# A change to a kernel

A Trainium2 kernel in Tile for eight cores. Each change is traced through the code before it is run; then its result is given, and at the end why.

## The inputs

From the reference program:

~~~python
D_MODEL = 2048
BATCH = 1
SEQ = 256
DEPTH = 2
N_META = 16
EPS = 1e-6
ATT_HEADS = 8
QK_NOPE = 128
QK_ROPE = 64
V_DIM = 128
Q_LORA = 512
KV_LORA = 256
ROPE_THETA = 10000.0
Q_BLOCK = 128
ATT_WIDTH = ATT_HEADS * V_DIM
SSM_GROUP = 16
SSM_WIDTH = D_MODEL - ATT_WIDTH
SSM_GROUPS = SSM_WIDTH // SSM_GROUP
SSM_STATE = 64
DT_MIN = 1e-3
DT_MAX = 1e-1
MIX_WIDTH = ATT_WIDTH + SSM_WIDTH
IN_COLS = Q_LORA + KV_LORA + QK_ROPE + SSM_WIDTH
D_FF = 5632
N_EXPERTS = 8
TOP_K = 2
D_FF_EXPERT = 1408
N_DENSE = (DEPTH + 1) // 2
N_MOE = DEPTH // 2
kernel_name = "hybrid_mla_s5_moe_encoder"
F32 = jnp.float32
~~~

The reference program's inputs, by name, type and shape, before any split over the cores:

~~~text
x: bfloat16 [1, 256, 2048]
meta_tokens: bfloat16 [16, 2048]
mix_norm: bfloat16 [2, 2048]
w_in: bfloat16 [2, 2048, 1856]
q_norm: bfloat16 [2, 512]
w_uq: bfloat16 [2, 512, 1536]
kv_norm: bfloat16 [2, 256]
w_ukv: bfloat16 [2, 256, 2048]
ssm_lambda_re: bfloat16 [2, 2, 64, 64]
ssm_lambda_im: bfloat16 [2, 2, 64, 64]
ssm_log_step: bfloat16 [2, 2, 64]
ssm_b_re: bfloat16 [2, 2, 64, 64, 16]
ssm_b_im: bfloat16 [2, 2, 64, 64, 16]
ssm_c_re: bfloat16 [2, 2, 64, 16, 64]
ssm_c_im: bfloat16 [2, 2, 64, 16, 64]
ssm_d: bfloat16 [2, 1024]
ssm_w_glu: bfloat16 [2, 1024, 1024]
attn_out_norm: bfloat16 [2, 1024]
ssm_out_norm: bfloat16 [2, 1024]
w_out: bfloat16 [2, 2048, 2048]
ffn_norm: bfloat16 [2, 2048]
dense_w_gate: bfloat16 [1, 2048, 5632]
dense_w_up: bfloat16 [1, 2048, 5632]
dense_w_down: bfloat16 [1, 5632, 2048]
moe_router: bfloat16 [1, 2048, 8]
moe_w_gate: bfloat16 [1, 8, 2048, 1408]
moe_w_up: bfloat16 [1, 8, 2048, 1408]
moe_w_down: bfloat16 [1, 8, 1408, 2048]
final_norm: bfloat16 [2048]
~~~

## The kernel

This version passes the check below. Parts that the changes do not touch are left out, as marked.

~~~python
import math
import numpy as np
from concourse import mybir
import concourse.bass as bass
F16 = mybir.dt.float16
BF = mybir.dt.bfloat16
F32 = mybir.dt.float32
U16 = mybir.dt.uint16
ALU = mybir.AluOpType
AF = mybir.ActivationFunctionType
AX = mybir.AxisListType
L = 272
META = 16
EPS = 1e-6
G8 = [list(range(8))]
R1, R2, R3, S, P = 0, 45056, 90112, 114688, 136960
MAGIC = 12582912.0
TWO_PI = 6.283185
def input_shard_spec():
    c8 = ("core_a", "core_b", "hbm")
    return {
        "w_uq": (None, None, c8),
# ... lines 23 to 43 left out
def _rope_consts():
    inv = 10000.0 ** (-np.arange(0, 64, 2, dtype=np.float64) / 64)
    ang = inv[:, None] * np.arange(L, dtype=np.float64)[None, :]
    c, s = np.cos(ang), np.sin(ang)
    cs = np.concatenate([c, c, s, s], 0)
    cd = np.concatenate([c, c, c, c], 0)
    sd = np.concatenate([s, s, s, s], 0)
    return cs, cd, sd
def kernel(tc, ins, outs):
    nc = tc.nc
    out = outs[0]
    V, A, PE, GP, SP = nc.vector, nc.scalar, nc.tensor, nc.gpsimd, nc.sync
# ... lines 56 to 62 left out
    NT = np.stack([nE, nE, nF, nF]).reshape(1, -1).repeat(128, 0)
    NM = np.stack([nE, nF]).reshape(1, -1).repeat(128, 0)
# ... lines 65 to 70 left out
    c4 = np.concatenate([(kk_[:, None] < kk_[None, :]).astype(np.float16), np.ones((128, 128), np.float16), np.tile(kk_[None, :].astype(np.float16), (128, 1))], 1)
    d_c4 = nc.inline_tensor(c4, name="k_c4")
    d_c3 = nc.inline_tensor(c3, name="k_c3")
    d_c1 = nc.inline_tensor(c1, name="k_c1")
    d_c2 = nc.inline_tensor(c2, name="k_c2")
    rows = np.arange(832)
# ... lines 77 to 85 left out
        for dup in range(2):
            sel[40 + j, dup * 64 + j] = 1
    for j in range(32):
        for dup in range(2):
# ... lines 90 to 92 left out
    with tc.manual_schedule(engines={mybir.EngineType.SP, mybir.EngineType.PE, mybir.EngineType.DVE, mybir.EngineType.Activation, mybir.EngineType.Pool}), tc.sbuf_pool(name="main", bufs=1) as pool, tc.psum_pool(name="ps", bufs=8) as pp:
        cnt = [0]
        def T(off, shape, dt, name):
            cnt[0] += 1
            return pool.tile(list(shape), dt, offset=off, name=f"{name}_{cnt[0]}", tag=f"{name}_{cnt[0]}")
        def PS():
            cnt[0] += 1
            return pp.tile([128, 512], F32, name="ps", tag="ps")
        def mm(o, l, r, st, sp):
            PE.matmul(o, lhsT=l, rhs=r, start=st, stop=sp)
        def warm(n):
            if not n:
                return
            wps = PS()
            for _ in range(n):
                mm(wps[:, :], I16[:], I16[:].unsqueeze(1).to_broadcast([128, 4, 128]), True, True)
        def xchg(dst, src, repeat=None, rearrange=None):
            with tc.collective(replica_groups=G8, shared_outs=[dst], sems=1) as cc:
                (recv,) = cc.sems
                inc = cc.remote_dma_broadcast_einops(dst.bitcast(U16), src.bitcast(U16), remote_sem=recv, repeat=repeat, rearrange=rearrange)
                cc.wait_inc(recv, inc, acquire=[dst])
        gdump = nc.dram_tensor("gdump", [16, 4], F16, kind="Internal")
        gcnt = [0]
        def gate(t):
            g = gcnt[0]
            gcnt[0] += 1
            SP.dma_start(out=gdump[g:g + 1, 0:2], in_=t)
        pof = [P + 57184]
        def small(shape, dt, name):
            n = int(np.prod(shape[1:])) * (4 if dt == F32 else 2)
            t = T(pof[0], shape, dt, name)
            pof[0] += (n + 31) // 32 * 32
            assert pof[0] <= 196608 - 512
            return t
        C2 = small([128, 4 + 64 + 32 + 35 + 10], F32, "c2")
        C1 = T(P, [128, 400], F32, "c1")
        SP.dma_start(out=C1[:], in_=d_c1[:, :])
        lamt = T(R3 + 14336, [32, 2, 2, 64], BF, "lamt")
        ldt = small([128, 32], BF, "ldt")
        gm0 = small([128, 16], F32, "gm0")
        gb = T(R3 + 14592, [16, 128], BF, "gb")
        XS = R2 + 28672
        xt = [T(XS + 4096 * j, [128, 2048], BF, "xt") for j in range(3)]
        SP.dma_start(out=xt[0][0:16, :], in_=ins["meta_tokens"][:, :])
        SP.dma_start(out=xt[0][16:128, :], in_=ins["x"][0, 0:112, :])
        SP.dma_start(out=xt[1][:, :], in_=ins["x"][0, 112:240, :])
        SP.dma_start(out=xt[2][0:16, :], in_=ins["x"][0, 240:256, :])
        xq = T(R3 + 23040, [128, 256], BF, "xq")
        SP.dma_start(out=xq[:], in_=ins["x"][0, 240:256, :].rearrange("t (c f) -> (t c) f", c=8))
        for i, nm in enumerate(("ssm_lambda_re", "ssm_lambda_im")):
            for dup in range(2):
                A.dma_start(out=lamt[:, i, dup, :], in_=ins[nm].rearrange("l d g p -> (l d g) p"))
        A.dma_start(out=C2[:], in_=d_c2[:, :])
        A.dma_start(out=ldt[:], in_=ins["ssm_log_step"].rearrange("l d g -> (l d g)").unsqueeze(0).to_broadcast([128, 32]))
        A.dma_start(out=gb[:], in_=ins["mix_norm"][0].rearrange("(k p) -> k p", p=128))
        PH = C2[:, 0:4]
        NT4 = C2[:, 4:68].rearrange("p (tj d) -> p tj d", d=2)
        NM2 = C2[:, 68:100].rearrange("p (tj d) -> p tj d", d=2)
        RJ = C2[:, 100:135]
        SGN = C2[:, 135:136]
        HPI = C2[:, 136:137]
        MHALF = C2[:, 137:145]
        ident = C1[:, 0:128]
        CS = C1[:, 128:400]
        C3 = T(P + 1600, [128, 544], F32, "c3")
        COSD, SIND = C3[:, 0:272], C3[:, 272:544]
# ... lines 159 to 161 left out
        I16 = T(P + 4288, [128, 128], F16, "i16")
        IBF = T(P + 4544, [128, 128], BF, "ibf")
        V.tensor_copy(IBF[:], ident)
        V.tensor_copy(I16[:], ident)
        H = T(P + 4800, [128, 2, L], F32, "h")
        smw = {}
        def load_win(l, part):
            w = smw.setdefault(l, {})
            if part == 0:
                w["win"] = T(S, [128, 16, 232], BF, "win")
            wi = ins["w_in"][l].rearrange("(k p) f -> p k f", p=128)
            for h in range(2):
                ks = slice(8 * h, 8 * h + 8)
                if part == 0:
                    SP.dma_start(out=w["win"][:, ks, 0:104], in_=wi[:, ks, bass.ds(pid * 104, 104)])
                else:
                    SP.dma_start(out=w["win"][:, ks, 104:232], in_=wi[:, ks, bass.ds(pid * 128 + 832, 128)])
        def load_small(l):
            w = smw.setdefault(l, {})
            w["wq"] = T(S + 17664, [128, 5, 256], BF, "wq")
            w["wkv"] = T(S + 20224, [128, 4, 256], BF, "wkv")
            GP.memset(w["wq"][:, 4, :], 0.0)
            GP.memset(w["wkv"][:, 0, :], 0.0)
            GP.memset(w["wkv"][:, 3, :], 0.0)
            q = ins["w_uq"][l]
            SP.dma_start(out=w["wq"][0:104, 0:4, 0:192], in_=q[0:416, :].rearrange("(s p) f -> p s f", p=104))
            SP.dma_start(out=w["wq"][0:96, 4, 0:192], in_=q[416:512, :])
            kv = ins["w_ukv"][l]
            SP.dma_start(out=w["wkv"][96:104, 0, :], in_=kv[0:8, :])
            SP.dma_start(out=w["wkv"][0:104, 1:3, :], in_=kv[8:216, :].rearrange("(s p) f -> p s f", p=104))
            SP.dma_start(out=w["wkv"][0:40, 3, :], in_=kv[216:256, :])
        def load_glu(l):
            w = smw[l]
            w["wglu"] = T(S + 15616, [128, 8, 128], BF, "wglu")
            SP.dma_start(out=w["wglu"][:], in_=ins["ssm_w_glu"][l].rearrange("(k p) f -> p k f", p=128))
            w["wout"] = T(S + 7424, [128, 16, 256], BF, "wout")
            for h in range(4):
                SP.dma_start(out=w["wout"][:, 4 * h:4 * h + 4, :], in_=ins["w_out"][l, 512 * h:512 * h + 512].rearrange("(k p) f -> p k f", p=128))
        rawt = [None] * 4
        def load_raw(i):
            nm = ("ssm_b_re", "ssm_b_im", "ssm_c_re", "ssm_c_im")[i]
            off = P + 36832 + 4096 * i if i < 2 else R3 + 14848 + 4096 * (i - 2)
            if i < 2:
                t = T(off, [32, 2, 1024], BF, "raw")
                for dup in range(2):
                    SP.dma_start(out=t[:, dup, :], in_=ins[nm].rearrange("l d g a b -> (l d g) (a b)"))
            else:
                t = T(off, [32, 16, 2, 64], BF, "raw")
                for dup in range(2):
                    SP.dma_start(out=t[:, :, dup, :], in_=ins[nm].rearrange("l d g a b -> (l d g) a b"))
            rawt[i] = t
        gsc = nc.dram_tensor("gsc", [2, 832], BF, kind="Internal")
        onebb = T(P + 45728 + 1024, [2, 64], BF, "oneb")
        V.memset(onebb[:], 1.0)
        SP.dma_start(out=gsc[:, 0:512], in_=ins["q_norm"][:, :])
        SP.dma_start(out=gsc[:, 512:768], in_=ins["kv_norm"][:, :])
        SP.dma_start(out=gsc[:, 768:832], in_=onebb[:])
# ... lines 219 to 225 left out
        def load_w0(k0, k1):
            for k in range(k0, k1):
                ksl = slice(128 * k, 128 * k + 128)
                SP.dma_start(out=W0[k // 8][:, k % 8, 0:704], in_=ins["dense_w_gate"][0, ksl, :])
                SP.dma_start(out=W0[k // 8][:, k % 8, 768:1408], in_=ins["dense_w_up"][0, ksl, 0:640])
        def load_w0_tail():
            for h in range(2):
                SP.dma_start(out=W0[h][:, :, 704:768], in_=ins["dense_w_up"][0, 1024 * h:1024 * h + 1024, 640:704].rearrange("(k p) f -> p k f", p=128))
# ... lines 234 to 239 left out
        def load_prm():
            for l in range(2):
                SP.dma_start(out=prm_b[0:104, l, 0:1], in_=gsc[l, bass.ds(pid * 104, 104)].unsqueeze(1))
        def load_prm2():
            for l in range(2):
                SP.dma_start(out=prm_b[:, l, 1:2], in_=ins["attn_out_norm"][l].unsqueeze(1))
                SP.dma_start(out=prm_b[:, l, 2:3], in_=ins["ssm_out_norm"][l].unsqueeze(1))
                SP.dma_start(out=prm_b[:, l, 3:5], in_=ins["ffn_norm"][l].rearrange("(k p) -> p k", p=128))
                SP.dma_start(out=prm_b[:, l, 5:7], in_=ins["mix_norm"][l, bass.ds(pid * 256, 256)].rearrange("(k p) -> p k", p=128))
                SP.dma_start(out=dtT[:, l, :], in_=ins["ssm_d"][l].rearrange("(g c) -> c g", c=16))
        onec = small([128, 4], BF, "onec")
        GP.memset(onec[:, 0:1], 1.0 / 2048)
        GP.memset(onec[:, 1:2], 1.0 / 1024)
        xo = [T(R2 + 23040 + 512 * j, [128, 256], BF, "xo") for j in range(3)]
        selb = T(P + 50176, [104, 256], F16, "selb")
        self_ = T(P + 45728, [104, 256], F32, "self")
        e8 = small([128, 8], F32, "e8")
        SP.dma_start(out=mkf[0:104, :], in_=d_mk[bass.ds(pid * 104, 104), :])
        load_small(0)
        load_prm()
        SP.dma_start(out=C3[:], in_=d_c3[:, :])
        SP.dma_start(out=self_[:], in_=d_sel[:, :])
        load_w0(0, 4)
        def load_rest0():
            SP.dma_start(out=xo[0][0:16, :], in_=ins["meta_tokens"][:, bass.ds(pid * 256, 256)])
            SP.dma_start(out=xo[0][16:128, :], in_=ins["x"][0, 0:112, bass.ds(pid * 256, 256)])
            SP.dma_start(out=xo[1][:, :], in_=ins["x"][0, 112:240, bass.ds(pid * 256, 256)])
            SP.dma_start(out=xo[2][0:16, :], in_=ins["x"][0, 240:256, bass.ds(pid * 256, 256)])
            load_glu(0)
            SP.dma_start(out=wr[:], in_=ins["moe_router"][0, bass.ds(pid * 256, 256), :].rearrange("(k p) e -> p k e", p=128))
            SP.dma_start(out=e8[:], in_=d_e8[bass.ds(pid * 128, 128), :])
            load_prm2()
            load_w0(4, 16)
            load_w0_tail()
        lamT = small([128, 2, 32], F32, "lamT")
        RAW = T(R2 + 24576, [128, 4, 16, 32], F16, "RAW")
        dtv = small([128, 32], F32, "dtv")
        def ssm_lam():
            ps = PS()
            for i in range(2):
                mm(ps[:, 32 * i:32 * i + 32], lamt[:, i].rearrange("r a b -> r (a b)"), IBF[0:32, 0:32], True, True)
            mm(ps[:, 64:80], gb[:], IBF[0:16, 0:16], True, True)
            V.tensor_copy(lamT[:].rearrange("p a b -> p (a b)"), ps[:, 0:64])
            V.tensor_copy(gm0[:], ps[:, 64:80])
            A.activation(out=dtv[:], in_=ldt[:], func=AF.Exp)
        def ssm_raw(i):
            ps = PS()
            for c in range(16):
                if i < 2:
                    src = rawt[i][:].rearrange("r u (p c) -> r c (u p)", c=16)[:, c, :]
                else:
                    src = rawt[i][:, c].rearrange("r u p -> r (u p)")
                mm(ps[:, 32 * c:32 * c + 32], src, IBF[0:32, 0:32], True, True)
            A.copy(RAW[:, i].rearrange("p c r -> p (c r)"), ps[:])
        def build_ssm(l, B0, B):
            sl = slice(16 * l, 16 * l + 16)
            n = [0]
            def sm():
                n[0] += 64
                assert n[0] <= 1536
                return T(B0 + n[0] - 64, [128, 16], F32, "bs")
            def tt(o, a, b, op):
                V.tensor_tensor(out=o, in0=a, in1=b, op=op)
            def fl2(t):
                return t.rearrange("p a b -> p (a b)")
            ZA = B0 + 1536
# ... lines 306 to 310 left out
            def nfrac(o, a, t):
                V.tensor_scalar(out=t, in0=a, scalar1=MAGIC, scalar2=None, op0=ALU.add)
                V.scalar_tensor_tensor(out=o, in0=t, scalar=MAGIC, in1=a, op0=ALU.subtract, op1=ALU.subtract)
# ... lines 314 to 330 left out
            tt(t3[:], li, li, ALU.mult)
            tt(den[:], den[:], t3[:], ALU.add)
            V.reciprocal(out=den[:], in_=den[:])
            er, e8r = sm(), sm()
            sn, csn, ab = sm(), sm(), sm()
            V.scalar_tensor_tensor(out=ab[:], in0=fr[:], scalar=-1.0, in1=fr[:], op0=ALU.mult, op1=ALU.max)
            yield
            A.activation(out=er[:], in_=rdt[:], func=AF.Exp)
            A.activation(out=e8r[:], in_=rdt[:], func=AF.Exp, scale=8.0)
            A.activation(out=mag[:], in_=mag[:], func=AF.Exp)
            A.activation(out=trn[:], in_=tcy[:], func=AF.Sin, scale=-TWO_PI)
            A.activation(out=sn[:], in_=fr[:], func=AF.Sin, scale=TWO_PI)
            A.activation(out=csn[:], in_=ab[:], func=AF.Sin, scale=-TWO_PI, bias=HPI)
            yield
            COS = T(P + 15776, [128, 16, 35], F32, "COS")
            SIN = T(P + 18016, [128, 16, 35], F32, "SIN")
            D0 = T(P + 20256, [128, 16, 35], F32, "D0")
            rcy = COS
            RE = GP if l else V
            RE.tensor_tensor(out=rcy[:], in0=f8[:].unsqueeze(2).to_broadcast([128, 16, 35]), in1=RJ.unsqueeze(1).to_broadcast([128, 16, 35]), op=ALU.mult)
            if l:
                GP.tensor_scalar(out=SIN[:], in0=rcy[:], scalar1=MAGIC, scalar2=None, op0=ALU.add)
                GP.tensor_scalar(out=SIN[:], in0=SIN[:], scalar1=MAGIC, scalar2=None, op0=ALU.subtract)
                GP.tensor_tensor(out=rcy[:], in0=SIN[:], in1=rcy[:], op=ALU.subtract)
            else:
                nfrac(rcy[:], rcy[:], SIN[:])
            tt(tT[:].rearrange("p (e u) j g -> p e u (j g)", e=2), trn[:].rearrange("p (e u) m -> p e u m", e=2), mag[:].unsqueeze(2).to_broadcast([128, 2, 2, 128]), ALU.mult)
            GP.tensor_copy(D0[:], e8r[:].unsqueeze(2).to_broadcast([128, 16, 35]))
            GP.memset(D0[:, :, 0:1], 0.0)
            yield
            Bre, Bim, Cre, Cim = (RAW[:, i, :, sl] for i in range(4))
            sh = [128, 8, 16, 16]
            def pterm(o, ta, xa):
                tt(o, tT[:, ta].unsqueeze(2).to_broadcast(sh), xa.unsqueeze(1).to_broadcast(sh), ALU.mult)
            EG = T(ZA, [128, 8, 16, 16], F16, "EG")
            tmpb = T(ZA + 4096, [128, 8, 16, 16], F16, "tmpb")
            ET = T(P + 22496, [128, 16, 128], F16, "ET")
            Fm = T(P + 26592, [128, 8, 16, 16], F16, "Fm")
            F2 = T(P + 30688, [128, 128, 16], F16, "F2")
            M = T(P + 34784, [128, 8, 128], F16, "M")
            pterm(EG[:], 0, Bre)
            pterm(tmpb[:], 1, Bim)
            tt(EG[:], EG[:], tmpb[:], ALU.add)
            yield
            A.activation(out=SIN[:], in_=rcy[:], func=AF.Sin, scale=SGN)
            V.scalar_tensor_tensor(out=COS[:], in0=rcy[:], scalar=-1.0, in1=rcy[:], op0=ALU.mult, op1=ALU.max)
            A.activation(out=COS[:], in_=COS[:], func=AF.Sin, scale=-TWO_PI, bias=HPI)
            EGf = EG[:].rearrange("p s c g -> p (s c) g")
            for q in range(4):
                ps = PS()
                for j in range(4):
                    mm(ps[:, 128 * j:128 * j + 128], EGf[:, :, 4 * q + j], I16[:], True, True)
                A.copy(fl2(ET[:, 4 * q:4 * q + 4]), ps[:])
            B.update(COS=COS, SIN=SIN, D0=D0, ET=ET, M=M)
            yield
            SE = GP
            def st(o, a, b, op):
                SE.tensor_tensor(out=o, in0=a, in1=b, op=op)
            nr, ni, sre, sim = sm(), sm(), sm(), sm()
            st(nr[:], er[:], csn[:], ALU.mult)
            SE.tensor_scalar(out=nr[:], in0=nr[:], scalar1=-1.0, scalar2=None, op0=ALU.add)
            st(ni[:], er[:], sn[:], ALU.mult)
            st(sre[:], nr[:], lr, ALU.mult)
            st(t3[:], ni[:], li, ALU.mult)
            st(sre[:], sre[:], t3[:], ALU.add)
            st(sre[:], sre[:], den[:], ALU.mult)
            st(sim[:], ni[:], lr, ALU.mult)
            st(t3[:], nr[:], li, ALU.mult)
            st(sim[:], sim[:], t3[:], ALU.subtract)
            st(sim[:], sim[:], den[:], ALU.mult)
            c_a = T(B0 + 12288, [128, 16, 16], F16, "cre")
            c_b = T(B0 + 12800, [128, 16, 16], F16, "cim")
            x1 = T(B0 + 11264, [128, 16, 16], F32, "x1")
            x2 = T(B0 + 13312, [128, 16, 16], F32, "x2")
            bc = lambda a: a.unsqueeze(1).to_broadcast([128, 16, 16])
            st(x1[:], Cre, bc(sre[:]), ALU.mult)
            st(x2[:], Cim, bc(sim[:]), ALU.mult)
            st(c_a[:], x1[:], x2[:], ALU.subtract)
            st(x1[:], Cre, bc(sim[:]), ALU.mult)
            st(x2[:], Cim, bc(sre[:]), ALU.mult)
            st(c_b[:], x1[:], x2[:], ALU.add)
            yield
            GP.tensor_tensor(out=tmpb[:], in0=tT[:, 3].unsqueeze(2).to_broadcast(sh), in1=c_b[:].unsqueeze(1).to_broadcast(sh), op=ALU.mult)
            pterm(Fm[:], 2, c_a[:])
            tt(Fm[:], Fm[:], tmpb[:], ALU.add)
            yield
            Bst = T(B0 + 13312, [128, 16, 16], F16, "bst")
            V.tensor_copy(Bst[0:64], Bre[0:64])
            V.tensor_copy(Bst[64:128], Bim[64:128])
            Ff = Fm[:].rearrange("p s c g -> p (s c) g")
            Fl = Fm[:].rearrange("p s c g -> p (s c g)")
            F2l = F2[:].rearrange("p a g -> p (a g)")
            KC = T(ZA, [16, 8, 240], F16, "KC")
            td = T(B0 + 13824, [16, 8, 16], F32, "td")
            tt(td[:], ident[0:16, 0:16].unsqueeze(1).to_broadcast([16, 8, 16]), dtT[:, l, :].unsqueeze(2).to_broadcast([16, 8, 16]), ALU.mult)
            for q in range(4):
                ps = PS()
                for j in range(2):
                    g = 2 * q + j
                    o = ps[0:16, 240 * j:240 * j + 240]
                    PE.matmul(o[:, 112:240], lhsT=Bst[:, :, g], rhs=Ff[:, :, g], start=True, stop=False, skip_group_check=True)
                    PE.matmul(o[:, 0:128], lhsT=Bst[:, :, 8 + g], rhs=Ff[:, :, 8 + g], start=False, stop=True, skip_group_check=True)
                p2 = ps[0:16, 0:480].rearrange("p (j c) -> p j c", j=2)
                A.copy(KC[:, 2 * q:2 * q + 2, :], p2)
                V.tensor_tensor(out=KC[:, 2 * q:2 * q + 2, 112:128], in0=p2[:, :, 112:128], in1=td[:, 2 * q:2 * q + 2, :], op=ALU.add)
            for s in range(8):
                SP.dma_start(out=M[16 * s:16 * s + 16, :, :], in_=KC[:, :, (7 - s) * 16:(7 - s) * 16 + 128])
            yield
            for q in range(4):
                ps = PS()
                mm(ps[0:64, :], I16[:, 64:128], Fl[:, 512 * q:512 * q + 512], True, True)
                mm(ps[64:128, :], I16[:, 0:64], Fl[:, 512 * q:512 * q + 512], True, True)
                A.copy(F2l[:, 512 * q:512 * q + 512], ps[:])
            B.update(F=Ff, F2=F2)
            yield
        def rs_tok(ms_src, n, name):
            r = T(misc(n * 4), [128, n], F32, name)
            V.tensor_scalar(out=r[:], in0=ms_src, scalar1=EPS, scalar2=None, op0=ALU.add)
            GP.tensor_tensor(out=r[:], in0=r[:], in1=MHALF[:, 0:n], op=ALU.pow)
            return r
        mof = [0]
        def misc(nbytes):
            nb = (nbytes + 31) // 32 * 32
            if mof[0] + nb > 1024:
                mof[0] = 0
            o = P + 50688 + mof[0]
            mof[0] += nb
            return o
        def rows_of(dst, cols, tts, doff, scale=None):
            diag = T(doff, [128, len(tts), 128], F32, "diag")
            V.tensor_tensor(out=diag[:], in0=ident.unsqueeze(1).to_broadcast([128, len(tts), 128]), in1=cols.unsqueeze(2).to_broadcast([128, len(tts), 128]), op=ALU.mult)
            ps = PS()
            w = tts[-1][1] - tts[0][0]
            for j, (a, b) in enumerate(tts):
                a0 = a - tts[0][0]
                mm(ps[:, a0:a0 + b - a], ones[0:b - a, :], diag[0:b - a, j, 0:b - a], True, True)
            A.copy(dst, ps[:, 0:w])
            return ps
        def part_ss(sqs, col, tts, base):
            ps = PS()
            for j, (a, b) in enumerate(tts):
                for i, s in enumerate(sqs):
                    mm(ps[0:b - a, j:j + 1], s[:, a - base:b - base], col, i == 0, i == len(sqs) - 1)
            return ps
        T0 = [(0, 128), (128, 256), (256, 272)]
        T1 = [(16, 144), (144, 272)]
        warm(7)
        ssm_lam()
        B = {}
        bgen = build_ssm(0, R3, B)
        XT = T(P + 6976, [128, 16, L], BF, "xt0")
        win0 = smw[0]["win"]
        wg32 = T(R2 + 12288, [128, 16, 104], F32, "wg32")
        whi = T(R2 + 5312, [128, 16, 104], F16, "whi")
        wlo = T(R2 + 8640, [128, 16, 104], F16, "wlo")
        wu0 = T(R2 + 40960, [128, 16, 128], F16, "wu0")
        def xtr(k0, k1):
            for k in range(k0, k1):
                ps = PS()
                for j, (a, b) in enumerate(T0):
                    mm(ps[:, a:b], xt[j][0:b - a, 128 * k:128 * k + 128], IBF[0:b - a, 0:b - a], True, True)
                if k < 4 or k % 2 == 0:
                    V.tensor_copy(XT[:, k, :], ps[:, 0:L])
                else:
                    A.copy(XT[:, k, :], ps[:, 0:L])
        ss0 = small([128, 3], F32, "ss0")
        GP.memset(ss0[:], 0.0)
        junk = T(R2 + 18944, [128, 2048], BF, "junk")
        sq8 = T(R3 + 23552, [128, 1], F32, "sq8")
        sel8 = T(R3 + 23616, [128, 16], F32, "sel8")
        def ssq(j):
            a, b = T0[j]
            if j == 2:
                A.activation(out=junk[:, 0:256], in_=xq[:], func=AF.Square, scale=2048.0 ** -0.5, accum_out=sq8[:])
                return
            A.activation(out=junk[0:b - a, :], in_=xt[j][0:b - a, :], func=AF.Square, scale=2048.0 ** -0.5, accum_out=ss0[0:b - a, j:j + 1])
        def wfold(h):
            ks = slice(8 * h, 8 * h + 8)
            gbc = lambda n: gm0[:, ks].unsqueeze(2).to_broadcast([128, 8, n])
            E_ = V if h else GP
            E_.tensor_tensor(out=wg32[:, ks], in0=win0[:, ks, 0:104], in1=gbc(104), op=ALU.mult)
            A.copy(whi[:, ks], wg32[:, ks])
        def ufold(h):
            ks = slice(8 * h, 8 * h + 8)
            gbc = lambda n: gm0[:, ks].unsqueeze(2).to_broadcast([128, 8, n])
            GP.tensor_tensor(out=wu0[:, ks], in0=win0[:, ks, 104:232], in1=gbc(128), op=ALU.mult)
        def wfold2(h):
            ks = slice(8 * h, 8 * h + 8)
            V.tensor_tensor(out=wlo[:, ks], in0=wg32[:, ks], in1=whi[:, ks], op=ALU.subtract)
        ssq(0)
        ssq(1)
        ssq(2)
        V.tensor_reduce(out=sel8[:], in_=ident.rearrange("p (t c) -> p t c", c=8), axis=AX.X, op=ALU.add)
        xtr(0, 16)
        ps = PS()
        mm(ps[0:16, 0:1], sel8[:], sq8[:], True, True)
        V.tensor_copy(ss0[0:16, 2:3], ps[0:16, 0:1])
        wfold(0)
        rh0t = rs_tok(ss0[:], 3, "rh0")
        wfold(1)
        wfold2(0)
        wfold2(1)
        for i in range(4):
            ssm_raw(i)
        warm(3)
        ufold(0)
        ufold(1)
        def prep0():
            V.tensor_copy(mkb[0:104, :], mkf[0:104, :])
            V.tensor_copy(prm[:, :, 0:1], prm_b[:, :, 0:1])
        def own_h():
            for m in range(2):
                ps = PS()
                for j, (a, b) in enumerate(T0):
                    mm(ps[:, a:b], xo[j][0:b - a, 128 * m:128 * m + 128], IBF[0:b - a, 0:b - a], True, True)
                A.copy(H[:, m, :], ps[:, 0:L])
        def send_A(l, gcol, q0, tts, hsq):
            w = L - q0
            n3 = len(tts)
            mA = T(P + 56064, [128, 2 * w + 2 * n3], F16, "mA")
            if n3 == 3:
                GP.memset(mA[:, 2 * w:], 0.0)
            for g in range(2):
                V.tensor_scalar(out=mA[:, g * w:(g + 1) * w], in0=H[:, g, q0:L], scalar1=prm[:, l, gcol + g:gcol + g + 1], scalar2=None, op0=ALU.mult)
            A.activation(out=hsq[:], in_=H[:, :, q0:L], func=AF.Square)
            ps = part_ss([hsq[:, 0], hsq[:, 1]], onec[:, 0:1], tts, q0)
            mv = mA[:, 2 * w:].bitcast(F32)
            for j, (a, b) in enumerate(tts):
                V.tensor_copy(mv[0:b - a, j:j + 1], ps[0:b - a, j:j + 1])
            XG = T(P + 6976, [128, 8, 2 * w + 2 * n3], F16, "XG")
            xchg(XG[:], mA[:], repeat="R p f -> S p R f")
            warm(10)
            ms = T(misc(12), [128, n3], F32, "msA")
            V.tensor_reduce(out=ms[:], in_=XG[:, :, 2 * w:].bitcast(F32).rearrange("p r c -> p c r"), axis=AX.X, op=ALU.add)
            r = rs_tok(ms[:], n3, "rA")
            return XG, r
        def mixer(l, get_x, rh, B, TA, W, loads, hooks):
# ... lines 568 to 572 left out
            XO = P + 6976
            nh = 1 if l else 2
            CW = nh * L
# ... lines 576 to 612 left out
            CG = T(P + 36832, [128, 8, L + 12], F16, "CG") if l else T(R2 + 28672, [128, 8, CW + 12], F16, "CG")
# ... lines 614 to 618 left out
            def ssm():
# ... lines 620 to 632 left out
                U = T(TA + 2592, [128, 8, 34], F16, "U")
# ... lines 634 to 655 left out
                    V.tensor_tensor(out=tA[:], in0=p1[:, 0:L].rearrange("p (g k) -> p g k", g=8), in1=B["COS"][:, ds, 1:35], op=ALU.mult)
                    V.tensor_tensor(out=tB[:], in0=p2[:, 0:L].rearrange("p (g k) -> p g k", g=8), in1=B["SIN"][:, ds, 1:35], op=ALU.mult)
                    V.tensor_tensor(out=v[:, ds, 1:35], in0=tA[:], in1=tB[:], op=ALU.add)
                    V.tensor_tensor_scan(out=fl(Gs[:, ds]), data0=fl(B["D0"][:, ds]), data1=fl(v[:, ds]), initial=0.0, op0=ALU.mult, op1=ALU.add)
# ... lines 660 to 693 left out
                GG = T(P + 41376, [128, 8, nq], F16, "GG")
                xchg(GG[:], mG[:], repeat="R p f -> S p R f")
                loads(1, GG[0:1, 0, 0:2])
                yield (g2, GG)
            def att():
                V.tensor_scalar(out=W["wq"][0:104, :, 192:224], in0=W["wq"][0:104, :, 160:192], scalar1=-1.0, scalar2=None, op0=ALU.mult)
# ... lines 700 to 702 left out
                msc = T(misc(24), [128, 6], F32, "msc")
                V.tensor_reduce(out=msc[:], in_=CG[:, :, CW:].bitcast(F32).rearrange("p r c -> p c r"), axis=AX.X, op=ALU.add)
                rc = rs_tok(msc[:], 6, "rc")
                rkv = rc[:, 0:3]
                Rk = T(TA + 15840, [128, L], F32, "Rk")
                rows_of(Rk[:], rkv, T0, TA + 19104)
                yield
                qn = T(XO, [128, nq], F32, "qn")
                qr = T(XO + 1088, [128, nq], F32, "qr")
# ... lines 712 to 724 left out
                V.tensor_tensor(out=kn[:], in0=psk[:, 0:L], in1=Rk[:], op=ALU.mult)
                yield
                psq, psr = PS(), PS()
                for o, c0 in ((psr, 128), (psq, 0)):
# ... lines 729 to 731 left out
                V.tensor_tensor(out=qr[:], in0=psr[:, 0:nq], in1=CS[:, q0:L], op=ALU.mult)
                A.copy(qn[:], psq[:, 0:nq])
                sc = 192.0 ** -0.5
                srq = T(misc(12), [128, 3], F32, "srq")
                V.tensor_scalar(out=srq[:], in0=rc[:, 3:6], scalar1=sc, scalar2=None, op0=ALU.mult)
                Vv = T(XO + 4352, [128, 3, 128], F16, "Vv")
                psv = PS()
                for j, (a, b) in enumerate(T0):
                    for s in range(4):
                        mm(psv[0:b - a, 128 * j:128 * j + 128], CG[0:104, 4 + s, a:b], W["wkv"][0:104, s, 128:256], s == 0, s == 3)
                for j, (a, b) in enumerate(T0):
                    A.activation(out=Vv[0:b - a, j, :], in_=psv[0:b - a, 128 * j:128 * j + 128], func=AF.Copy, scale=rkv[0:b - a, j:j + 1])
                yield
                Pm = T(XO + 5120, [128, 3, L], F16, "Pm")
                PT = T(XO + 6752, [128, 3, nq], F16, "PT")
# ... lines 747 to 785 left out
                OG = T(P + 36832, [128, 8, nq + 2 * n3], F16, "OG")
                xchg(OG[:], mO[:], repeat="R p f -> S p R f")
                yield OG
            gs, ga = ssm(), att()
            next(gs)
            hk("postU")
            next(ga)
            hk("att0")
            next(ga)
            next(gs)
            next(ga)
            hk("att1")
            g2, GG = next(gs)
            next(ga)
            OG = next(ga)
            def glu():
# ... lines 802 to 804 left out
                th = T(TA + 22272, [128, nq], F32, "th")
                A.activation(out=th[:], in_=psg[:, 0:nq], func=AF.Tanh, scale=0.5)
                V.scalar_tensor_tensor(out=g2[:], in0=th[:], scalar=1.0, in1=g2[:], op0=ALU.add, op1=ALU.mult)
                mS = T(P + 52832, [128, nq + 2 * n3], F16, "mS")
                GP.memset(mS[:, nq:], 0.0)
# ... lines 810 to 816 left out
                SG = T(P + 45728, [128, 8, nq + 2 * n3], F16, "SG")
# ... lines 818 to 820 left out
            SG = glu()
            def omm(pw, buf, kb0, m):
                for k in range(8):
                    mm(pw[m][:, 0:nq], W["wout"][:, kb0 + k, 128 * m:128 * m + 128], buf[:, k, 0:nq], k == 0, k == 7)
            def orow(buf, ro):
                ms = T(misc(12), [128, n3], F32, "ms")
                V.tensor_reduce(out=ms[:], in_=buf[:, :, nq:].bitcast(F32).rearrange("p r c -> p c r"), axis=AX.X, op=ALU.add)
                r = rs_tok(ms[:], n3, "rs")
                R = T(ro, [128, nq], F32, "R")
                rows_of(R[:], r[:], tq, TA + 19104)
                return R
            def oadd(pw, R, m):
                t = T(TA + 3136 + 1088 * m, [128, nq], F32, "wo")
                V.tensor_tensor(out=t[:], in0=pw[m][:, 0:nq], in1=R[:], op=ALU.mult)
                V.tensor_tensor(out=H[:, m, q0:L], in0=H[:, m, q0:L], in1=t[:], op=ALU.add)
# ... lines 836 to 838 left out
            RO = orow(OG, TA + 16928)
# ... lines 840 to 843 left out
            RS = orow(SG, TA + 18016)
            oadd(pz, RS, 0)
            oadd(pz, RS, 1)
        def glu_hid(pg, pu, R, R05, n, hid_out, i, base, rows=128):
            a = T(base, [128, n], F32, "ga")
            b = T(base + 1088, [128, n], F32, "gb")
            t = T(base + 2176 + 1088 * (i % 2), [128, n], F32, "gt")
            V.tensor_tensor(out=a[0:rows], in0=pg, in1=R[0:rows], op=ALU.mult)
            V.tensor_tensor(out=b[0:rows], in0=pu, in1=R05[0:rows], op=ALU.mult)
            A.activation(out=t[0:rows], in_=a[0:rows], func=AF.Tanh, scale=0.5)
            V.scalar_tensor_tensor(out=t[0:rows], in0=t[0:rows], scalar=1.0, in1=a[0:rows], op0=ALU.add, op1=ALU.mult)
            V.tensor_tensor(out=hid_out, in0=t[0:rows], in1=b[0:rows], op=ALU.mult)
        def loads0(step, t):
            if step == 0:
                gate(t)
                load_rest0()
        def rows0():
            prep0()
            next(bgen)
            next(bgen)
        def postC0():
            next(bgen)
        def postU0():
            next(bgen)
            next(bgen)
        def att0():
            next(bgen)
        def att1():
            for _ in bgen:
                pass
            V.tensor_copy(prm[:, :, 1:8], prm_b[:, :, 1:8])
            own_h()
        mixer(0, lambda k: XT[:, k, :], lambda: rh0t[:], B, R2, smw[0], loads0, {"rows": rows0, "postC": postC0, "postU": postU0, "att0": att0, "att1": att1})
        hsq = T(R2 + 23360, [128, 2, L], BF, "hsq")
        XG, rA = send_A(0, 3, 0, T0, hsq)
        gate(XG[0:1, 0, 0:2])
        DD = T(R3, [128, 6, 2048], BF, "DD")
        for k in range(6):
            n = 128 if k < 5 else 64
            if n == 64:
                GP.memset(DD[64:128, k, :], 0.0)
            SP.dma_start(out=DD[0:n, k, :], in_=ins["dense_w_down"][0, 128 * k:128 * k + n, :])
        load_win(1, 0)
# ... lines 887 to 889 left out
        MG = [T(R2 + 22528 * i, [128, 8, 1408], BF, "MG") for i in range(2)]
        MU = [T(R1 + 22528 * i, [128, 8, 1408], BF, "MU") for i in range(2)]
        def load_moe(t, nm, k0, k1):
            for k in range(k0, k1):
                SP.dma_start(out=t[k // 8][:, k % 8, :], in_=ins[nm][0, 0, 128 * k:128 * k + 128, :])
        B1 = {}
        bgen = build_ssm(1, R2 + 28672, B1)
        RF = T(P + 49024, [128, L], F32, "RF")
# ... lines 898 to 900 left out
        GP.memset(hid[64:128, 5, :], 0.0)
        next(bgen)
        next(bgen)
        wsel = lambda k: (W0[k // 8], k % 8)
        xk = lambda k: XG[:, k // 2, (k % 2) * L:(k % 2 + 1) * L]
        for f in range(5):
            pg, pu = PS(), PS()
            for o, w in ((pg, 0), (pu, 768)):
                for k in range(16):
                    t, kk = wsel(k)
                    mm(o[:, 0:L], t[:, kk, w + 128 * f:w + 128 * f + 128], xk(k), k == 0, k == 15)
            glu_hid(pg[:, 0:L], pu[:, 0:L], RF, RF, L, hid[:, f, :], f, P + 51712)
            if f < 4:
                next(bgen)
            if f == 2:
                next(bgen)
        pg = PS()
        for k in range(16):
            t, kk = wsel(k)
            mm(pg[:, 0:L], t[:, kk, 640:768], xk(k), k == 0, k == 15)
        glu_hid(pg[0:64, 0:L], pg[64:128, 0:L], RF, RF, L, hid[0:64, 5, :], 5, P + 51712, rows=64)
        src = [T(P + 6976 + 4352 * g, [128, 8, L], F16, "a2s") for g in range(2)]
        dst = [T(P + 36832 + 4352 * g, [128, 8, L], F16, "a2d") for g in range(2)]
# ... lines 924 to 942 left out
        NQ = 256
# ... lines 944 to 947 left out
        def loads1(step, t):
            gate(t)
            if step == 0:
                load_moe(MU, "moe_w_up", 0, 16)
# ... lines 952 to 955 left out
        SP.dma_start(out=C4[:], in_=d_c4[:, :])
        TRI, ON16, IOTA = C4[:, 0:128], C4[:, 128:256], C4[:, 256:384]
        V.tensor_tensor(out=wrg[:], in0=wr[:], in1=prm[:, 1, 3:5].unsqueeze(2).to_broadcast([128, 2, 8]), op=ALU.mult)
# ... lines 959 to 962 left out
        A.activation(out=hsq[:], in_=H[:, :, META:L], func=AF.Square)
# ... lines 964 to 987 left out
        def Q(shape, dt, name):
            n = int(np.prod(shape[1:])) * (2 if dt in (F16, BF) else 4)
            t = T(qo[0], shape, dt, name)
            qo[0] += (n + 31) // 32 * 32
            assert qo[0] <= P + 28640
            return t
        lgm = Q([128, 2, 9], F32, "lgm")
        V.tensor_reduce(out=lgm[:].rearrange("p j c -> p (j c)"), in_=XT2[:, :, 512:548].bitcast(F32).rearrange("p r c -> p c r"), axis=AX.X, op=ALU.add)
        rr = rs_tok(lgm[:, :, 8], 2, "rr")
        lg = Q([128, 2, 8], F32, "lg")
        V.tensor_tensor(out=lg[:], in0=lgm[:, :, 0:8], in1=rr[:].unsqueeze(2).to_broadcast([128, 2, 8]), op=ALU.mult)
# ... lines 999 to 1002 left out
        V.tensor_tensor(out=lo8[:], in0=lg[:], in1=e8[:].unsqueeze(1).to_broadcast([128, 2, 8]), op=ALU.mult)
        lo = Q([128, 2], F32, "lo")
        V.tensor_reduce(out=lo[:], in_=lo8[:], axis=AX.X, op=ALU.add)
        mask = Q([128, 2], F32, "mask")
        V.tensor_tensor(out=mask[:], in0=lo[:], in1=m8[:, :, 1], op=ALU.is_ge)
# ... lines 1008 to 1016 left out
        V.tensor_tensor(out=mr[:], in0=mask[:], in1=rr[:], op=ALU.mult)
        pos = Q([128, 4], F32, "pos")
        V.tensor_copy(pos[:, 0:3], psp[:, 0:3])
        ST = T(P + 19872, [128, 2, 128], F16, "ST")
        SG_ = T(P + 20896, [128, 2, 128], F16, "SGt")
        S2 = T(P + 20384, [128, 2, 128], F16, "S2")
        XA = T(P + 45728, [128, 16, 128], F16, "XA")
        hid = T(P + 24576, [128, 11, 128], F16, "hid1")
        Y = T(P + 15776, [128, 2048], F16, "Y")
# ... lines 1026 to 1031 left out
        ga = Q([128, 2, 2], F32, "ga")
        V.tensor_tensor(out=ga[:, :, 0], in0=m8[:, :, 1], in1=m8[:, :, 0], op=ALU.subtract)
        V.tensor_tensor(out=ga[:, :, 1], in0=lo[:], in1=m8[:, :, 0], op=ALU.subtract)
        A.activation(out=ga[:], in_=ga[:], func=AF.Exp)
        go = Q([128, 2], F32, "go")
        V.tensor_scalar(out=go[:], in0=ga[:, :, 0], scalar1=2.0, scalar2=2.0, op0=ALU.mult, op1=ALU.add)
        V.reciprocal(out=go[:], in_=go[:])
        V.tensor_tensor(out=go[:], in0=go[:], in1=ga[:, :, 1], op=ALU.mult)
        V.tensor_tensor(out=go[:], in0=go[:], in1=mask[:], op=ALU.mult)
        def moe_gather():
            for q in range(4):
                ps = PS()
                for i in range(4):
                    k = 4 * q + i
                    for j in range(2):
                        mm(ps[:, 128 * i:128 * i + 128], XT2[:, k // 2, 256 * j + 128 * (k % 2):256 * j + 128 * (k % 2) + 128], ST[:, j, :], j == 0, j == 1)
                o = XA[:, 4 * q:4 * q + 4, :].rearrange("p a b -> p (a b)")
                if q % 2 == 0:
                    V.tensor_copy(o, ps[:])
                else:
                    A.copy(o, ps[:])
        def moe_s2():
            for j in range(2):
                V.tensor_scalar(out=SG_[:, j, :], in0=IOTA, scalar1=pos[:, j:j + 1], scalar2=go[:, j:j + 1], op0=ALU.is_equal, op1=ALU.mult)
            ps = PS()
            for j in range(2):
                mm(ps[:, 128 * j:128 * j + 128], SG_[:, j, :], I16[:], True, True)
            A.copy(S2[:].rearrange("p j t -> p (j t)"), ps[:, 0:256])
# ... lines 1060 to 1108 left out
        SP.dma_start(out=gfb[:], in_=ins["final_norm"].rearrange("(k p) -> p k", p=128))
# ... lines 1110 to 1112 left out
        V.tensor_tensor(out=hf[:], in0=pf[:].rearrange("p (m t) -> p m t", m=16), in1=gf[:].unsqueeze(2).to_broadcast([128, 16, 32]), op=ALU.mult)
        sqf = T(P + 17984, [128, 16, 32], BF, "sqf")
        A.activation(out=sqf[:].rearrange("p m t -> p (m t)"), in_=pf[:], func=AF.Square)
# ... lines 1116 to 1127 left out
        V.tensor_scalar(out=mF[:], in0=pso[:], scalar1=rf[:, 0:1], scalar2=None, op0=ALU.mult)
        FG = T(P + 6976, [128, 8, 512], BF, "FG")
# ... lines 1130 to 1134 left out
~~~

## The check

Each version is built for the chip and then run in the instruction-level simulator with its race detector on. The run must end, and the outputs must be finite and agree with the reference within bounds. A version can fail by a data race, a semaphore race, a deadlock, NaN or inf, wrong values, a read of memory that it has not written, or a refusal by the build. The simulator fills memory that was never written with NaN and refuses most reads of bytes that still belong to an earlier tile. Tile gives a tile its slot at its first write; tiles of one tag take their slots in the order in which the code first writes them, while other ready work may be reordered; a deadlock over slots is found when the kernel is built. The race detector takes semaphore waits and drains, with what follows from them, as order. Queue order serves between TensorE's matmuls and transposes, except in the row-tile case below; on another engine it does not order a compute instruction's write after an earlier compute instruction's read, whatever the distance. It also counts as data races, when nothing orders them, two engines on one PSUM bank and 32-partition quadrant, reads included; two matmuls from different row tiles of one tiling mode into one bank and quadrant; and two Pool instructions in which different Q7 cores both read or both write the same 16 partitions, the cores being counted from each operand's start partition. A wait on an engine's compute instruction covers its earlier compute instructions. Most reads of SBUF or PSUM bytes last written under another tensor's name are refused, padding included.

## Change 1, to the kernel above

~~~diff
--- before.py
+++ after.py
@@ -126,7 +126,7 @@
             return t
         C2 = small([128, 4 + 64 + 32 + 35 + 10], F32, "c2")
         C1 = T(P, [128, 400], F32, "c1")
-        SP.dma_start(out=C1[:], in_=d_c1[:, :])
+        SP.dma_start(out=C1[:, 0:128], in_=d_c1[:, 0:128])
         lamt = T(R3 + 14336, [32, 2, 2, 64], BF, "lamt")
         ldt = small([128, 32], BF, "ldt")
         gm0 = small([128, 16], F32, "gm0")
@@ -137,14 +137,14 @@
         SP.dma_start(out=xt[0][16:128, :], in_=ins["x"][0, 0:112, :])
         SP.dma_start(out=xt[1][:, :], in_=ins["x"][0, 112:240, :])
         SP.dma_start(out=xt[2][0:16, :], in_=ins["x"][0, 240:256, :])
+        SP.dma_start(out=gb[:], in_=ins["mix_norm"][0].rearrange("(k p) -> k p", p=128))
         xq = T(R3 + 23040, [128, 256], BF, "xq")
         SP.dma_start(out=xq[:], in_=ins["x"][0, 240:256, :].rearrange("t (c f) -> (t c) f", c=8))
+        GP.dma_start(out=C2[:], in_=d_c2[:, :])
         for i, nm in enumerate(("ssm_lambda_re", "ssm_lambda_im")):
             for dup in range(2):
-                A.dma_start(out=lamt[:, i, dup, :], in_=ins[nm].rearrange("l d g p -> (l d g) p"))
-        A.dma_start(out=C2[:], in_=d_c2[:, :])
-        A.dma_start(out=ldt[:], in_=ins["ssm_log_step"].rearrange("l d g -> (l d g)").unsqueeze(0).to_broadcast([128, 32]))
-        A.dma_start(out=gb[:], in_=ins["mix_norm"][0].rearrange("(k p) -> k p", p=128))
+                GP.dma_start(out=lamt[:, i, dup, :], in_=ins[nm].rearrange("l d g p -> (l d g) p"))
+        GP.dma_start(out=ldt[:], in_=ins["ssm_log_step"].rearrange("l d g -> (l d g)").unsqueeze(0).to_broadcast([128, 32]))
         PH = C2[:, 0:4]
         NT4 = C2[:, 4:68].rearrange("p (tj d) -> p tj d", d=2)
         NM2 = C2[:, 68:100].rearrange("p (tj d) -> p tj d", d=2)
@@ -258,6 +258,7 @@
         load_small(0)
         load_prm()
         SP.dma_start(out=C3[:], in_=d_c3[:, :])
+        SP.dma_start(out=C1[:, 128:400], in_=d_c1[:, 128:400])
         SP.dma_start(out=self_[:], in_=d_sel[:, :])
         load_w0(0, 4)
         def load_rest0():
@@ -341,7 +342,6 @@
             A.activation(out=trn[:], in_=tcy[:], func=AF.Sin, scale=-TWO_PI)
             A.activation(out=sn[:], in_=fr[:], func=AF.Sin, scale=TWO_PI)
             A.activation(out=csn[:], in_=ab[:], func=AF.Sin, scale=-TWO_PI, bias=HPI)
-            yield
             COS = T(P + 15776, [128, 16, 35], F32, "COS")
             SIN = T(P + 18016, [128, 16, 35], F32, "SIN")
             D0 = T(P + 20256, [128, 16, 35], F32, "D0")
@@ -354,35 +354,15 @@
                 GP.tensor_tensor(out=rcy[:], in0=SIN[:], in1=rcy[:], op=ALU.subtract)
             else:
                 nfrac(rcy[:], rcy[:], SIN[:])
+            yield
             tt(tT[:].rearrange("p (e u) j g -> p e u (j g)", e=2), trn[:].rearrange("p (e u) m -> p e u m", e=2), mag[:].unsqueeze(2).to_broadcast([128, 2, 2, 128]), ALU.mult)
+            A.activation(out=SIN[:], in_=rcy[:], func=AF.Sin, scale=SGN)
+            V.scalar_tensor_tensor(out=COS[:], in0=rcy[:], scalar=-1.0, in1=rcy[:], op0=ALU.mult, op1=ALU.max)
+            A.activation(out=COS[:], in_=COS[:], func=AF.Sin, scale=-TWO_PI, bias=HPI)
             GP.tensor_copy(D0[:], e8r[:].unsqueeze(2).to_broadcast([128, 16, 35]))
             GP.memset(D0[:, :, 0:1], 0.0)
             yield
             Bre, Bim, Cre, Cim = (RAW[:, i, :, sl] for i in range(4))
-            sh = [128, 8, 16, 16]
-            def pterm(o, ta, xa):
-                tt(o, tT[:, ta].unsqueeze(2).to_broadcast(sh), xa.unsqueeze(1).to_broadcast(sh), ALU.mult)
-            EG = T(ZA, [128, 8, 16, 16], F16, "EG")
-            tmpb = T(ZA + 4096, [128, 8, 16, 16], F16, "tmpb")
-            ET = T(P + 22496, [128, 16, 128], F16, "ET")
-            Fm = T(P + 26592, [128, 8, 16, 16], F16, "Fm")
-            F2 = T(P + 30688, [128, 128, 16], F16, "F2")
-            M = T(P + 34784, [128, 8, 128], F16, "M")
-            pterm(EG[:], 0, Bre)
-            pterm(tmpb[:], 1, Bim)
-            tt(EG[:], EG[:], tmpb[:], ALU.add)
-            yield
-            A.activation(out=SIN[:], in_=rcy[:], func=AF.Sin, scale=SGN)
-            V.scalar_tensor_tensor(out=COS[:], in0=rcy[:], scalar=-1.0, in1=rcy[:], op0=ALU.mult, op1=ALU.max)
-            A.activation(out=COS[:], in_=COS[:], func=AF.Sin, scale=-TWO_PI, bias=HPI)
-            EGf = EG[:].rearrange("p s c g -> p (s c) g")
-            for q in range(4):
-                ps = PS()
-                for j in range(4):
-                    mm(ps[:, 128 * j:128 * j + 128], EGf[:, :, 4 * q + j], I16[:], True, True)
-                A.copy(fl2(ET[:, 4 * q:4 * q + 4]), ps[:])
-            B.update(COS=COS, SIN=SIN, D0=D0, ET=ET, M=M)
-            yield
             SE = GP
             def st(o, a, b, op):
                 SE.tensor_tensor(out=o, in0=a, in1=b, op=op)
@@ -398,6 +378,7 @@
             st(t3[:], nr[:], li, ALU.mult)
             st(sim[:], sim[:], t3[:], ALU.subtract)
             st(sim[:], sim[:], den[:], ALU.mult)
+            yield
             c_a = T(B0 + 12288, [128, 16, 16], F16, "cre")
             c_b = T(B0 + 12800, [128, 16, 16], F16, "cim")
             x1 = T(B0 + 11264, [128, 16, 16], F32, "x1")
@@ -409,6 +390,27 @@
             st(x1[:], Cre, bc(sim[:]), ALU.mult)
             st(x2[:], Cim, bc(sre[:]), ALU.mult)
             st(c_b[:], x1[:], x2[:], ALU.add)
+            yield
+            sh = [128, 8, 16, 16]
+            def pterm(o, ta, xa):
+                tt(o, tT[:, ta].unsqueeze(2).to_broadcast(sh), xa.unsqueeze(1).to_broadcast(sh), ALU.mult)
+            EG = T(ZA, [128, 8, 16, 16], F16, "EG")
+            tmpb = T(ZA + 4096, [128, 8, 16, 16], F16, "tmpb")
+            ET = T(P + 22496, [128, 16, 128], F16, "ET")
+            Fm = T(P + 26592, [128, 8, 16, 16], F16, "Fm")
+            F2 = T(P + 30688, [128, 128, 16], F16, "F2")
+            M = T(P + 34784, [128, 8, 128], F16, "M")
+            pterm(EG[:], 0, Bre)
+            pterm(tmpb[:], 1, Bim)
+            tt(EG[:], EG[:], tmpb[:], ALU.add)
+            yield
+            EGf = EG[:].rearrange("p s c g -> p (s c) g")
+            for q in range(4):
+                ps = PS()
+                for j in range(4):
+                    mm(ps[:, 128 * j:128 * j + 128], EGf[:, :, 4 * q + j], I16[:], True, True)
+                A.copy(fl2(ET[:, 4 * q:4 * q + 4]), ps[:])
+            B.update(COS=COS, SIN=SIN, D0=D0, ET=ET, M=M)
             yield
             GP.tensor_tensor(out=tmpb[:], in0=tT[:, 3].unsqueeze(2).to_broadcast(sh), in1=c_b[:].unsqueeze(1).to_broadcast(sh), op=ALU.mult)
             pterm(Fm[:], 2, c_a[:])
@@ -431,9 +433,21 @@
                     PE.matmul(o[:, 112:240], lhsT=Bst[:, :, g], rhs=Ff[:, :, g], start=True, stop=False, skip_group_check=True)
                     PE.matmul(o[:, 0:128], lhsT=Bst[:, :, 8 + g], rhs=Ff[:, :, 8 + g], start=False, stop=True, skip_group_check=True)
                 p2 = ps[0:16, 0:480].rearrange("p (j c) -> p j c", j=2)
-                A.copy(KC[:, 2 * q:2 * q + 2, :], p2)
+                if q % 2 == 0 or l:
+                    A.copy(KC[:, 2 * q:2 * q + 2, :], p2)
+                else:
+                    V.tensor_copy(KC[:, 2 * q:2 * q + 2, :], p2)
                 V.tensor_tensor(out=KC[:, 2 * q:2 * q + 2, 112:128], in0=p2[:, :, 112:128], in1=td[:, 2 * q:2 * q + 2, :], op=ALU.add)
-            for s in range(8):
+            if l == 0:
+                Z16 = T(B0 + 14336, [16, 240], F16, "z16")
+                GP.memset(Z16[:], 0.0)
+                GP.tensor_copy(Z16[:, 112:128], I16[0:16, 0:16])
+                for q in range(4):
+                    ps = PS()
+                    for s in range(8):
+                        mm(ps[:, 0:256].rearrange("p (j c) -> p j c", j=2), Z16[:, 112 - 16 * s:240 - 16 * s], KC[:, 2 * q:2 * q + 2, (7 - s) * 16:(7 - s) * 16 + 128], s == 0, s == 7)
+                    V.tensor_copy(fl2(M[:, 2 * q:2 * q + 2]), ps[:, 0:256])
+            for s in range(8 if l else 0):
                 SP.dma_start(out=M[16 * s:16 * s + 16, :, :], in_=KC[:, :, (7 - s) * 16:(7 - s) * 16 + 128])
             yield
             for q in range(4):
@@ -474,10 +488,11 @@
             return ps
         T0 = [(0, 128), (128, 256), (256, 272)]
         T1 = [(16, 144), (144, 272)]
-        warm(7)
+        warm(12)
         ssm_lam()
         B = {}
         bgen = build_ssm(0, R3, B)
+        next(bgen)
         XT = T(P + 6976, [128, 16, L], BF, "xt0")
         win0 = smw[0]["win"]
         wg32 = T(R2 + 12288, [128, 16, 104], F32, "wg32")
@@ -507,8 +522,7 @@
         def wfold(h):
             ks = slice(8 * h, 8 * h + 8)
             gbc = lambda n: gm0[:, ks].unsqueeze(2).to_broadcast([128, 8, n])
-            E_ = V if h else GP
-            E_.tensor_tensor(out=wg32[:, ks], in0=win0[:, ks, 0:104], in1=gbc(104), op=ALU.mult)
+            GP.tensor_tensor(out=wg32[:, ks], in0=win0[:, ks, 0:104], in1=gbc(104), op=ALU.mult)
             A.copy(whi[:, ks], wg32[:, ks])
         def ufold(h):
             ks = slice(8 * h, 8 * h + 8)
@@ -530,9 +544,6 @@
         wfold(1)
         wfold2(0)
         wfold2(1)
-        for i in range(4):
-            ssm_raw(i)
-        warm(3)
         ufold(0)
         ufold(1)
         def prep0():
@@ -704,6 +715,7 @@
                 V.tensor_reduce(out=msc[:], in_=CG[:, :, CW:].bitcast(F32).rearrange("p r c -> p c r"), axis=AX.X, op=ALU.add)
                 rc = rs_tok(msc[:], 6, "rc")
                 rkv = rc[:, 0:3]
+                yield
                 Rk = T(TA + 15840, [128, L], F32, "Rk")
                 rows_of(Rk[:], rkv, T0, TA + 19104)
                 yield
@@ -734,6 +746,7 @@
                 sc = 192.0 ** -0.5
                 srq = T(misc(12), [128, 3], F32, "srq")
                 V.tensor_scalar(out=srq[:], in0=rc[:, 3:6], scalar1=sc, scalar2=None, op0=ALU.mult)
+                yield
                 Vv = T(XO + 4352, [128, 3, 128], F16, "Vv")
                 psv = PS()
                 for j, (a, b) in enumerate(T0):
@@ -792,7 +805,14 @@
             next(ga)
             hk("att0")
             next(ga)
-            next(gs)
+            next(ga)
+            hk("att1a")
+            if l:
+                next(gs)
+                next(ga)
+            else:
+                next(ga)
+                next(gs)
             next(ga)
             hk("att1")
             g2, GG = next(gs)
@@ -860,20 +880,23 @@
         def rows0():
             prep0()
             next(bgen)
-            next(bgen)
         def postC0():
             next(bgen)
+            next(bgen)
         def postU0():
+            for i in range(4):
+                ssm_raw(i)
+        def nx():
             next(bgen)
+        def nx2():
             next(bgen)
-        def att0():
             next(bgen)
         def att1():
             for _ in bgen:
                 pass
             V.tensor_copy(prm[:, :, 1:8], prm_b[:, :, 1:8])
             own_h()
-        mixer(0, lambda k: XT[:, k, :], lambda: rh0t[:], B, R2, smw[0], loads0, {"rows": rows0, "postC": postC0, "postU": postU0, "att0": att0, "att1": att1})
+        mixer(0, lambda k: XT[:, k, :], lambda: rh0t[:], B, R2, smw[0], loads0, {"rows": rows0, "postC": postC0, "postU": postU0, "att0": nx2, "att1a": nx, "att1": att1})
         hsq = T(R2 + 23360, [128, 2, L], BF, "hsq")
         XG, rA = send_A(0, 3, 0, T0, hsq)
         gate(XG[0:1, 0, 0:2])
@@ -910,9 +933,8 @@
                     t, kk = wsel(k)
                     mm(o[:, 0:L], t[:, kk, w + 128 * f:w + 128 * f + 128], xk(k), k == 0, k == 15)
             glu_hid(pg[:, 0:L], pu[:, 0:L], RF, RF, L, hid[:, f, :], f, P + 51712)
-            if f < 4:
-                next(bgen)
-            if f == 2:
+            next(bgen)
+            if f == 1:
                 next(bgen)
         pg = PS()
         for k in range(16):
~~~

### Trace

1. Hunks in order.
- C1 load is split: columns 0:128 early, 128:400 after C3, both on SP.
- `gb` load moves from the ACT queue to SP, ahead of `xq`. C2, `lamt` and `ldt` loads move to the Pool queue, after `gb` in the code.
- `build_ssm`: yields move. The SIN/COS activations come before EG, and the Pool stage (sre/sim, c_a/c_b) comes before EG/ET.
- KC evacuation alternates ACT and VectorE for l=0. M for l=0 is built by matmuls with new `Z16`, not by DMAs.
- `warm(12)`, an early `next(bgen)`, and `wfold` wholly on Pool. `ssm_raw` moves to `postU0`.
- `att` gains two yields, the mixer gains hook `att1a`, and the layer-0 hooks and the layer-1 loop counts change.

2. C1 halves. `ident` is C1[:,0:128] and `CS` is C1[:,128:400]. The ranges are disjoint. The IBF copy reads only the first and `qr` reads the second much later. Both are written under the name c1, so this closes.

3. The queue moves touch tiles placed at hand offsets, so bytes are needed. `lamt = T(R3 + 14336, [32, 2, 2, 64], BF)`: 2·2·64·2 = 512 bytes, so R3+14336..14848 on partitions 0..31. `gb = T(R3 + 14592, [16, 128], BF)`: 256 bytes, so R3+14592..14848 on partitions 0..15. They overlap in `lamt[0:16, 1]`. raw 2 starts at R3+14848, so it does not touch them.

4. How does the old text survive that overlap? There the code first writes `lamt`, then `gb`, and both are read in `ssm_lam`. Overwriting `lamt` before its read would be refused or give wrong lambda. A tile gets its slot at its first write, and a tile is released only after all its accessors. So the old `gb` DMA must wait for the two `lamt` matmuls. PE order there is `mm(... lamt[:, i] ...)` for i=0,1, then `mm(ps[:, 64:80], gb[:], ...)`. The lamt matmuls need IBF (VectorE, from C1 on SP) and the lamt DMAs, which stand earlier on the ACT queue. Nothing there needs gb, so the old order drains.

5. Question: does the new order drain? Now the code writes `gb` first, on SP, and `lamt` afterwards, on Pool. Taken in code order, `gb` holds R3+14592..14848 until its last accessor, the third matmul of `ssm_lam`. The `lamt` tile then needs those bytes free before its first DMA. PE is under `manual_schedule`, so its queue keeps code order: lamt i=0, lamt i=1, gb. The gb matmul stands behind the lamt matmuls, these wait for the lamt DMAs, and the lamt DMAs wait for gb's release. That is a cycle: lamt DMA → gb matmul → lamt matmul → lamt DMA.

6. Can the scheduler hand the slot to `lamt` first instead? The tags differ, so the one-tag order does not bind them. SP has C1 and four xt loads before gb; Pool has only the C2 load before lamt. If lamt came first, gb on SP would wait for the lamt matmuls, which need only C1 (earlier on SP) and Pool's DMAs, and the kernel would drain. The Trainium skill does not say which is chosen. Code order places gb first, and the five SP issues ahead of it are short (about 50 ns of sequencer dispatch each, as the skill page on DMA puts it), while SWDGE descriptors are written by Pool's cores. The cycle is likely but not certain.

7. Yields for l=0, assuming none in the omitted part. Y1 ab, Y2 rcy, Y3 D0, Y4 sim, Y5 c_b, Y6 EG, Y7 ET plus `B.update`, Y8 Fm, Y9 M, Y10 F2. Calls: early next Y1, `rows` Y2, `postC` Y3 and Y4, `postU` runs `ssm_raw`, `att0` Y5 and Y6, `att1a` Y7, then `next(gs)` reads COS/D0/ET, then `att1` takes the rest. RAW is first read in the Y5 part, after `postU`. In the old order M also came only in `att1`. The order holds.

8. `att` yields: the five old calls become seven with the two added. Calls are one before `att0`, two after it, one in either branch after `att1a`, one more, one after `att1`, and OG: seven. `hk` is left out, so how it treats a missing name is not seen.

9. Layer 1: two calls plus six in the loop make eight, ending at Fm (Y8). Before, seven calls ended at Fm (Y7). The rest is omitted, but the remaining count (M, F2) is unchanged.

10. `ssm_raw` late: raw 0/1 lie at P+36832..45024. M ends at P+36832, while GG and OG in that range come after. RAW lies at R2+24576..28672, between xo's end and CG's start. No printed write intrudes.

11. `Z16` at R3+14336..14816: td ends at 13824+512 = 14336, raw 2 begins at 14848, and lamt/gb are long read by then. Memset and copy are both Pool, start partition 0, with the same cores. Slice 112−16s:240−16s: s=0 gives 112:240, s=3 gives 64:192, s=7 gives 0:128. Element k lands at output row 16s+k, as the old DMA did. Eight accumulating matmuls in 256 columns of one bank, K=16, start only at s=0. The values are F16 taken through fp32 by one nonzero term, so they are exact. VectorE evacuates PSUM. Legal.

12. KC by VectorE, then the VectorE add to columns 112:128: the same engine reads PSUM, and Tile supplies the wait. COS/SIN at P+15776 onward lie past XT's end (P+6976+8704 = P+15680). `wfold` on Pool has SBUF operands only.

13. c_a/c_b/x1/x2 now come before EG/tmpb. EG and tmpb end at B0+1536+8192 = B0+9728; x1 starts at 11264. tT was already needed after c_b in the old order (`pterm(Fm[:], 2, c_a[:])`), so it stays intact.

14. Weighing: the only fault found is the lamt/gb overlap with its first-write order reversed, ahead of every other concern. With code order deciding the slot, the build should report a slot deadlock. Should overlap be resolved without waiting, the gb read would instead hit lamt's bytes. A pass needs the scheduler to place lamt first. The forecast is a deadlock, with real doubt.

Verdict before the run: it deadlocks (chance of passing: 42 in 100).

### Result

The version deadlocked.

~~~text
concourse.bass_interp.DeadlockException: Deadlock detected!
Tile lamt_3_107 (needed by I-122, InstDMACopy from kernel.py::146) is waiting for a slot of tag 'lamt_3' (without tag= or offset=, a tile's tag is its name) of pool 'main' (bufs=1); live tiles on the bytes of that tag's free slots: gb_6_110.
If tiles on the same bytes must be live at the same time, give one of them other bytes, for example with offset= or a larger ring window.
Core 0, ins I-123, InstDMACopy from kernel.py::146 deadlocked waiting for instruction I-122, InstDMACopy from kernel.py::146 to start in instruction I-123
Core 0, ins I-124, InstDMACopy from kernel.py::146 deadlocked waiting for instruction I-123, InstDMACopy from kernel.py::146 to start in instruction I-124
Core 0, ins I-126, InstDMACopy from kernel.py::147 deadlocked waiting for instruction I-125, InstDMACopy from kernel.py::146 to start in instruction I-126
Core 0, ins I-129, InstMemset from kernel.py::160 deadlocked waiting for instruction I-126, InstDMACopy from kernel.py::147 to start in instruction I-129
Core 0, ins I-163, InstMemset from kernel.py::236 deadlocked waiting for instruction I-129, InstMemset from kernel.py::160 to start in instruction I-163
Core 0, ins I-168, InstMemset from kernel.py::251 deadlocked waiting for instruction I-163, InstMemset from kernel.py::236 to start in instruction I-168
Core 0, ins I-169, InstMemset from kernel.py::252 deadlocked waiting for instruction I-168, InstMemset from kernel.py::251 to start in instruction I-169
Core 0, ins I-179, InstMemset from kernel.py::183 deadlocked waiting for instruction I-169, InstMemset from kernel.py::252 to start in instruction I-179
Core 0, ins I-180, InstMemset from kernel.py::184 deadlocked waiting for instruction I-179, InstMemset from kernels/kernel
~~~

## Trying a fix

Step 5 found this: `lamt_3_107`, needed by I-122 of line 146, waits on bytes held live by `gb_6_110`. I-123 to I-126 and the Pool memsets I-129 to I-180 queue behind it; the message is cut after I-180. Separate bytes for `gb` keep its early SP load.

~~~diff
--- before.py
+++ after.py
@@ -131,5 +131,5 @@
         ldt = small([128, 32], BF, "ldt")
         gm0 = small([128, 16], F32, "gm0")
-        gb = T(R3 + 14592, [16, 128], BF, "gb")
+        gb = T(P + 6976, [16, 128], BF, "gb")
         XS = R2 + 28672
         xt = [T(XS + 4096 * j, [128, 2048], BF, "xt") for j in range(3)]
~~~

`gb` now takes P+6976 to P+7232, above `H`, which ends at P+6976. `XT` reuses those bytes, but its first write in `xtr` follows `ssm_lam`, whose matmul is the last use of `gb`. The `lamt` loads then need no release. Remaining risks are a left-out early tile under `XT` and a fault in the reordered `build_ssm`, the new hooks or `Z16` that the early deadlock hid; a pass is somewhat more likely. Chance of passing: 70 in 100.

The patched version passed the check.

The run confirms that `gb` at P+6976 ends the deadlock; it was not run on a chip. The patch cures the fault for the check and keeps the early SP load. The only order that it adds, `XT` after the last use of `gb`, already lay in code order. That no left-out early tile lies under `XT` was a guess from unprinted lines. The other hunks passed together and were not tested alone. The printed lines show no second place to mend.

## Why change 1 failed

Of tiles placed by offset that overlap, Tile keeps the first writes in program order, each waiting for the last use of the tiles written earlier on its bytes. This is settled from the tools' source. Before the change both loads sat on the ACT queue with `lamt` first, so `gb` waited only for two matmuls that need nothing of `gb`. In the change `gb` is written first, and its last use, the third matmul of `ssm_lam`, stands on PE behind the two that read `lamt`.

On a chip. The build stops while the instructions are being ordered, so no program exists and nothing reaches a chip.

The trace in hindsight. The forecast was right, by the right cause. Step 5 decided it, after step 3's byte sums and step 4's old order. Step 6's doubt is settled: the first writes of overlapping tiles keep program order whatever their tags, so the scheduler could not place `lamt` first. One phrase is false, without weight for the verdict: step 1's "`wfold` wholly on Pool" holds only for its multiply, since `A.copy(whi[:, ks], wg32[:, ks])` stays on ACT. Step 7 rested on left-out lines of `build_ssm` ("assuming none in the omitted part"), step 8 on the unprinted `hk`, step 9 on the omitted rest of layer 1. Step 14's alternative, "the gb read would instead hit lamt's bytes", was a guess; the message shows a wait for the slot. The patched version changes only the offset of `gb`, so the moved yields, `Z16` matmuls and late `ssm_raw` named in steps 7 to 11 remain under a passing check.

To carry over. When the first writes of two tiles with overlapping hand-set offsets change queue or order, compute both byte ranges and check that no use of the tile written first in the code waits, through an engine's queue or through its own operands, for anything that needs the other tile.
